# A change to a kernel

A Trainium2 kernel in Tile. Each change is traced through the code before it is run; then its result is given, and at the end why.

## The inputs

From the reference program:

~~~python
D_MODEL = 1024
BATCH = 1
SEQ = 512
DEPTH = 1
CTX_LEN = 256
GRID_W = 64
N_SUB = 3
N_MOD = 3 * N_SUB
FFN_HIDDEN = 2816
GLA_HEADS = 4
GLA_DK = 128
GLA_DV = 256
GLA_KEY = GLA_HEADS * GLA_DK
GLA_VAL = GLA_HEADS * GLA_DV
GLA_RANK = 16
GLA_TAU = 16.0
GLA_CHUNK = 64
LRU_WIDTH = 1024
LRU_BLOCKS = 8
LRU_BW = LRU_WIDTH // LRU_BLOCKS
LRU_C = 8.0
CONV_K = 4
EPS = 1e-6
IN_SIZES = (GLA_KEY, GLA_KEY, GLA_VAL, GLA_VAL, GLA_RANK, GLA_RANK,
            LRU_WIDTH, LRU_WIDTH, D_MODEL, D_MODEL)
IN_WIDTH = 2 * GLA_KEY + 2 * GLA_VAL + 2 * GLA_RANK + 2 * LRU_WIDTH + 2 * D_MODEL
kernel_name = "hybrid_gla_rglru_macaron_prefix_block"
_drawn_inputs = setup_inputs
def setup_inputs(seed: int = 0) -> dict:
    key = jax.random.key(seed)
    ks = jax.random.split(key, 32)
    nrm = jax.random.normal
    D = D_MODEL
    p = (jax.random.uniform(ks[25], (DEPTH, 2, LRU_WIDTH), minval=0.9, maxval=0.999)) ** (1.0 / LRU_C)
    return {
        "x": nrm(ks[0], (BATCH, SEQ, D)),
        "c": nrm(ks[1], (BATCH, D)),
        "ctx": nrm(ks[2], (BATCH, CTX_LEN, D)),
        "c_ctx": nrm(ks[3], (D,)),
        "w_ada": nrm(ks[4], (DEPTH, D, N_MOD * D)) * (0.5 * D ** -0.5),
        "b_ada": nrm(ks[5], (DEPTH, N_MOD * D)) * 0.02,
        "norm_w": 1.0 + 0.05 * nrm(ks[6], (DEPTH, N_SUB, D)),
        "ffn1_wi": nrm(ks[7], (DEPTH, D, 2 * FFN_HIDDEN)) * D ** -0.5,
        "ffn1_wo": nrm(ks[8], (DEPTH, FFN_HIDDEN, D)) * FFN_HIDDEN ** -0.5,
        "ffn2_wi": nrm(ks[9], (DEPTH, D, 2 * FFN_HIDDEN)) * D ** -0.5,
        "ffn2_wo": nrm(ks[10], (DEPTH, FFN_HIDDEN, D)) * FFN_HIDDEN ** -0.5,
        "w_in": nrm(ks[11], (DEPTH, D, IN_WIDTH)) * D ** -0.5,
        "gla_fup": nrm(ks[12], (DEPTH, 2, GLA_RANK, GLA_KEY)) * GLA_RANK ** -0.5,
        "gla_fb": nrm(ks[13], (DEPTH, 2, GLA_KEY)) * 0.1,
        "gla_norm_w": 1.0 + 0.05 * nrm(ks[14], (DEPTH, GLA_DV)),
        "conv_w": nrm(ks[15], (DEPTH, CONV_K, LRU_WIDTH)) * CONV_K ** -0.5,
        "conv_b": nrm(ks[16], (DEPTH, LRU_WIDTH)) * 0.02,
        "lru_wr": nrm(ks[17], (DEPTH, 2, LRU_BLOCKS, LRU_BW, LRU_BW)) * LRU_BW ** -0.5,
        "lru_br": nrm(ks[18], (DEPTH, 2, LRU_WIDTH)) * 0.02,
        "lru_wi": nrm(ks[19], (DEPTH, 2, LRU_BLOCKS, LRU_BW, LRU_BW)) * LRU_BW ** -0.5,
        "lru_bi": nrm(ks[20], (DEPTH, 2, LRU_WIDTH)) * 0.02,
        "lru_lam": jnp.log(p) - jnp.log1p(-p),
        "w_out_gla": nrm(ks[21], (DEPTH, GLA_VAL, D)) * GLA_VAL ** -0.5,
        "w_out_lru": nrm(ks[22], (DEPTH, LRU_WIDTH, D)) * LRU_WIDTH ** -0.5,
        "w_o": nrm(ks[23], (DEPTH, D, D)) * D ** -0.5,
        "final_norm_w": 1.0 + 0.05 * nrm(ks[24], (D,)),
    }
def setup_inputs(seed=0):
    import zlib
    import numpy as np
    out = dict(_drawn_inputs(seed))
    spreads = {}
    factors = {'gla_fup': 3.137,
     'gla_fb': 8.0,
     'gla_norm_w': 8.0,
     'lru_br': 64.0,
     'lru_bi': 37.34,
     'conv_b': 3.064}
    for name, (base, spread) in spreads.items():
        noise = np.random.default_rng([zlib.crc32(name.encode()), seed]).standard_normal(out[name].shape)
        drawn = base * np.exp(spread * noise) if base else spread * noise
        out[name] = __import__('jax').numpy.asarray(drawn.astype(out[name].dtype))
    for name, factor in factors.items():
        out[name] = (out[name] * factor).astype(out[name].dtype)
    return out
~~~

## The kernel

This version passes the check below. Parts that the changes do not touch are left out, as marked.

~~~python
from contextlib import ExitStack
from itertools import chain, cycle
import concourse.bass as bass
import concourse.tile as tile
from concourse import mybir
from concourse.masks import make_identity
from concourse._compat import with_exitstack
F32 = mybir.dt.float32
F32R = mybir.dt.float32r
I32 = mybir.dt.int32
AF = mybir.ActivationFunctionType
ALU = mybir.AluOpType
AX = mybir.AxisListType
PSUM = bass.MemoryType.PSUM
P = 128
D = 1024
KT = D // P
SEQ = 512
CTX = 256
TOK = SEQ + CTX
HID = 2816
HM = HID // P
HEADS = 4
DK = 128
DV = 256
CH = 64
TAU = 16.0
EPS = 1e-6
O_Q, O_K, O_V, O_G, O_FD, O_XL, O_YL, O_GA, O_GB = 0, 512, 1024, 2048, 3072, 3104, 4128, 5152, 6176
class Block:
# ... lines 31 to 40 left out
    def n(self, s):
        self.uid += 1
        return f"{s}_{self.uid}"
    def psum(self, pairs):
        self.banks.close()
        self.pairs = pairs
        pool = lambda n: self.banks.enter_context(self.tc.tile_pool(name=self.n("ps"), bufs=n, space=PSUM, reuse_waits="tile"))
        if pairs:
            self.ps = pool(pairs)
        self.pss = pool(8 - 2 * pairs)
    def big(self):
        return self.ps.tile([P, 1024], F32, tag="mm", name=self.n("mm"))
    def small(self):
        return self.pss.tile([P, 512], F32, tag="sm", name=self.n("sm"))
# ... lines 55 to 61 left out
    def load_raw(self, parts, kts):
        out = []
        for k in range(0, kts, 4):
# ... lines 65 to 67 left out
            at = 0
# ... lines 69 to 75 left out
        pool, bufs = next(self.piece_pools)
# ... lines 77 to 92 left out
    def grow(self, pool, slots, raws):
        self.rings.append((pool, slots, raws))
        self.room += slots
        self.piece_pools, self.raw_pools = (cycle([(r[0], r[k]) for r in self.rings for _ in range(r[k])]) for k in (1, 2))
# ... lines 97 to 102 left out
    def next_w(self):
        self.fetch()
        n, w = self.pending.pop(0)
        self.live.append(n)
        return w
    def done_w(self):
        self.room += self.live.pop(0)
        self.fetch()
    def piece_items(self, part):
        st = {}
# ... lines 113 to 122 left out
    def gemm(self, jobs, segs, kts=KT, order=None):
        nc = self.nc
        for kt in order or range(kts):
            for ps, w, c0, cols in jobs:
                for i in range(3):
                    wk = w[kt // 2][i // 2][:, kt % 2, c0 : c0 + cols]
                    for s0, width, x in segs:
                        xs = x(kt)[(0, 1, 0)[i]]
                        dst, d0 = (ps[s0 // 512], s0 % 512) if isinstance(ps, list) else (ps, s0)
                        nc.tensor.matmul(
                            dst[:cols, d0 : d0 + width], wk, xs,
                            start=(kt == 0 and i == 0), stop=(kt == kts - 1 and i == 2),
                        )
    def half_items(self, w, r0, c0):
        nc, st = self.nc, {}
# ... lines 138 to 178 left out
        add = lambda o, x, y: nc.vector.tensor_tensor(out=o, in0=x, in1=y, op=ALU.add)
# ... lines 180 to 209 left out
    def useg(self, s, t0=0, w=None):
        w = (SEQ, CTX)[s] if w is None else w
        hi, lo = ((self.ul_hi, self.ul_lo), (self.uc_hi, self.uc_lo))[s]
        return (s * SEQ + t0, w, lambda kt: (hi[:, kt, t0 : t0 + w], lo[:, kt, t0 : t0 + w]))
    @property
    def both(self):
        return [self.useg(0), self.useg(1)]
    @property
    def lat(self):
        return [self.useg(0)]
    def whole(self, eng, out, hi, lo):
        eng.tensor_tensor(out=out, in0=hi.bitcast(F32), in1=lo.bitcast(F32), op=ALU.add)
    def columns(self, g, parts):
# ... lines 223 to 225 left out
        rows = g.tile([n, P], F32, name=f"rows_{name}")
        cols = self.const.tile([P, n], F32, name=f"cols_{name}")
        at, out = 0, {}
# ... lines 229 to 237 left out
    def setup(self):
# ... lines 239 to 250 left out
        self.b_ada, self.nw = v["b_ada"], v["nw"]
# ... lines 252 to 262 left out
        self.mod = c.tile([P, 9, 2, KT], F32, name="mod")
# ... lines 264 to 285 left out
    def lru_scales(self):
# ... lines 287 to 305 left out
        N = 9
# ... lines 307 to 323 left out
    def ada_first(self, t):
        nc, g = self.nc, self.tmp
        raws = [self.ada_raw(c, t) for c in (1, 0)]
        ps = self.small()
        for kt in range(KT):
            nc.tensor.matmul(ps[:2, :256], self.cs[:, kt, :], raws[0][:, kt, :], start=kt == 0, stop=kt == KT - 1)
        rows = g.tile([4, 2, 256], F32, tag="arow", name=self.n("arow"), bufs=1)
# ... lines 331 to 334 left out
        ps = self.small()
        for kt in range(KT):
# ... lines 337 to 342 left out
        ps = self.small()
# ... lines 344 to 352 left out
    def ada_load(self, chunk, t, k, bufs=2):
# ... lines 354 to 359 left out
        for kt in range(2):
# ... lines 361 to 373 left out
    def ada_gate(self):
        nc, g = self.nc, self.tmp
        raws, parts, rows, cols = [], [], None, None
        for n in range(18):
            if 0 < n < 17:
                t, k = divmod(n - 1, 4)
                hi, lo = parts.pop(0)
                ps = self.small()
                for kt in range(2):
                    for i, w in enumerate((hi, lo)):
                        nc.tensor.matmul(ps[:4, :256], self.cs4[:, 2 * k + kt, :], w[:, kt * 256 : (kt + 1) * 256],
                                         start=kt == 0 and i == 0, stop=kt == 1 and i == 1)
                if k == 0:
                    if cols:
                        cols()
                    rows = [g.tile([P, 2, 256], F32, tag="acc", name=self.n("acc"), bufs=1),
                            g.tile([4, SEQ], F32, tag="ar", name=self.n("ar"), bufs=1).rearrange("p (k n) -> p k n", k=2)]
                nc.scalar.copy(rows[k // 2][:4, k % 2, :], ps[:4, :256])
                if k == 3:
                    cols = lambda t=t, rows=rows: self.gate_cols(t, rows)
            if n < 16:
                while len(raws) < 2 and n + len(raws) < 16:
                    raws.append(self.ada_load(2, *divmod(n + len(raws), 4)))
                parts.append(self.ada_split())
                self.split(*parts[-1], raws.pop(0).rearrange("p k n -> p (k n)"))
            if n == 17:
                cols()
            yield
    def gate_cols(self, t, rows):
        nc = self.nc
        ps = self.small()
        for j in range(2):
            for k in range(4):
                nc.tensor.matmul(ps[:, 2 * j : 2 * j + 2], rows[k // 2][:4, k % 2, j * P : (j + 1) * P], self.pairs4,
                                 start=k == 0, stop=k == 3)
        k0 = 2 * t
        for s in range(2):
            m = self.hg[:, s, k0 : k0 + 2]
            nc.vector.tensor_tensor(out=m, in0=ps[:, s:4:2], in1=self.b_ada[:, 2 * KT + k0 : 2 * KT + k0 + 2], op=ALU.add)
            nc.vector.tensor_scalar(out=m, in0=m, scalar1=0.5, scalar2=None, op0=ALU.mult)
    def ada_sum(self, acc, ns, dst, r0):
        nc, g = self.nc, self.tmp
        w = ns * 256
        hi, lo = acc
        ps = self.small()
        for s in range(ns):
            for i, x in enumerate((hi, lo)):
                nc.tensor.matmul(ps[:1, s * 256 : (s + 1) * 256], self.ones_r[:, 0:1], x[:, s * 256 : (s + 1) * 256], start=i == 0, stop=i == 1)
# ... lines 422 to 442 stand in the diff
            while pieces and len(raws) < bufs:
                raws.append(self.ada_load(*pieces.pop(0), bufs))
            return raws.pop(0)
        for n, (c, t) in enumerate(jobs):
# ... lines 447 to 453 stand in the diff
            w = ns * 256
            hi, lo = self.ada_split()
            self.split(hi[:, :w], lo[:, :w], acc.rearrange("p s n -> p (s n)")[:, :w])
            todo.append(lambda hi=hi, lo=lo, r0=2 * ns * n: self.ada_sum((hi, lo), ns, rows, r0))
            yield
        turn = self.setup_rest() if extra else None
        yield
        todo.pop()()
        yield
        if extra:
            turn()
            self.masks()
# ... lines 466 to 473 stand in the diff
    def modmul(self, i, s, k0=0, k1=KT):
        nc = self.nc
        a = self.amul[:, i, s, k0:k1]
        nc.vector.scalar_tensor_tensor(out=a, in0=self.mod[:, 3 * i + 1, s, k0:k1], scalar=1.0,
                                       in1=self.nw[:, i * KT + k0 : i * KT + k1], op0=ALU.add, op1=ALU.mult)
        nc.vector.tensor_scalar(out=a, in0=a, scalar1=-0.5, scalar2=None, op0=ALU.mult)
    def tt(self, shape, dt=F32):
        t = (self.tmpb or self.tmp).tile([P, self.tw], dt, tag="t", name=self.n("t"), bufs=self.tb)
# ... lines 482 to 485 left out
    def sq_acc(self, kt, s, t0=0, w=None):
        nc = self.nc
        w = (SEQ, CTX)[s] if w is None else w
        if kt == 0 and (s, t0) not in self.ssq:
            self.ssq[s, t0] = self.tmp.tile([P, w], F32, tag=f"ssq{s}_{t0}", name=self.n("ssq"), bufs=1)
# ... lines 491 to 498 left out
        ps = self.small()
        nc.tensor.matmul(ps[:, :w], self.ones, src, start=True, stop=True)
        self.rstd(ps[:, :w], w, mean, out)
    def log_exp(self, after=None):
# ... lines 503 to 507 left out
    def in_turn(self, ins):
        if self.turn is not None:
            self.tc.add_manual_dep(ins.ins, self.turn.ins.name,
                                   mybir.DependencyInfo(mybir.DependencyClass.NoSync, mybir.DependencyReason.DATA), reason="in_turn")
        self.turn = ins
# ... lines 513 to 521 left out
    def modulate(self, i, s, t0=0, w=None):
        w = (SEQ, CTX)[s] if w is None else w
        R = self.ssq[s, t0]
        self.rstd_bcast(R, w, D, R)
        for kt in range(KT):
            self.modulate_tile(i, s, kt, t0, w, R)
    paired = (0, 4, 1, 5, 2, 6, 3, 7)
    def modulate_tile(self, i, s, kt, t0, w, R, x=None):
# ... lines 530 to 536 left out
        if kt in ((2, 5, 7) if i else ()) and x is None:
# ... lines 538 to 574 left out
        for t0, n in ((0, 4), (4, 2)):
# ... lines 576 to 598 left out
    def ffn(self, i, first, tail, fillers, after, between, tail_pool):
        nc = self.nc
        ctx = i == 0
        W = TOK if ctx else SEQ
        N = W // 2
        bufs = max(k1 - k0 for k0, k1 in self.parts[i])
        fill = lambda: next(fillers, None)
        wide = lambda: self.wide(W)
        for k0, k1 in self.parts[i]:
# ... lines 608 to 611 left out
            def keep(s):
                acts.append([self.act.tile([P, W], F32R, tag="a" + k, name=self.n("a" + k), bufs=bufs) for k in "hl"])
# ... lines 614 to 622 left out
            def half_pair():
                ss = [silu(), silu()]
                at = lambda i, j: ss[i][:, j * N : (j + 1) * N]
                def gate(i, j, c=None):
                    if c is not None:
                        self.last_silu = nc.scalar.activation(c, c, AF.Silu)
                    return at(i, j)
# ... lines 630 to 645 left out
            last = k1 == HM
# ... lines 647 to 677 left out
        w, (lat, c) = self.start[n]
        for kt in kts:
# ... lines 680 to 689 left out
        for kt in range(4):
# ... lines 691 to 696 left out
        for kt in range(4):
            self.split(*self.T[0][kt], first[kt])
        self.half_operands(lambda k, t, kt: tuple(y[:, 4 * k + kt, t * N : (t + 1) * N] for y in (self.u_hi, self.u_lo)))
    def first_latent(self):
# ... lines 701 to 703 left out
        def products(n, segs, order=None):
# ... lines 705 to 711 left out
        def sums(kt):
            a, c = self.half_sums(kt, [self.x0[kt], self.x0[kt + 4]], [xs[kt], xs[kt + 4]])
            self.split(*self.T[0][kt], a)
            cs.append(c)
        for kt in self.paired:
# ... lines 717 to 720 left out
        for kt in range(1, 4):
            sums(kt)
        self.T[3] = [[self.x0p.tile([P, N], F32R, tag="x0", name=self.n("T3"), bufs=KT) for _ in range(2)] for _ in range(4)]
        for kt in range(4):
            self.split(*self.T[3][kt], cs[kt], "p")
        products(1, [self.useg(0, 0, N)])
        for n in range(2):
            products(n, [self.useg(0, N, N)], self.paired)
# ... lines 729 to 735 stand in the diff
        raw = tmp.tile([96, 2, 512], F32, tag="fur", name="fur", bufs=1)
        th = tmp.tile([96, 2, 512], F32R, tag="fut", name="fut", bufs=1)
        self.fu = self.gx.tile([96, 2, 512], F32R, name="fu")
# ... lines 739 to 744 left out
        nc.vector.tensor_tensor(out=self.fu[64:96], in0=raw[64:96], in1=th[64:96].bitcast(F32), op=ALU.subtract)
    def fd_weights(self):
        nc = self.nc
        raw = self.load_raw([(self.a["w_in"][0], 0, O_FD, 32)] * 3, KT)
        out = []
        for k in range(0, KT, 2):
            h, l = (t.rearrange("p (k n) -> p k n", k=2) for t in self.ring())
# ... lines 752 to 765 stand in the diff
        for s0, w in ((0, SEQ), (SEQ, CTX)):
            nc.tensor.matmul(ps[:, s0 : s0 + w], self.fu[:, d, hd * DK : (hd + 1) * DK], self.x3[:, s0 : s0 + w], start=True, stop=True)
        fb = self.fb[:, d * HEADS + hd : d * HEADS + hd + 1]
        e = g.tile([P, TOK], F32, tag="lg_e", name=self.n("lge"), bufs=1)
        b = g.tile([P, TOK], F32, tag="lg_b", name=self.n("lgb"), bufs=2)
        nc.scalar.activation(e, ps[:, :TOK], AF.Abs, bias=fb)
        nc.vector.tensor_scalar(out=b, in0=ps[:, :TOK], scalar1=fb, scalar2=0.0, op0=ALU.add, op1=ALU.min)
        nc.scalar.activation(e, e, AF.Exp, scale=-1.0)
        nc.scalar.activation(e, e, AF.Ln, bias=1.0)
        nc.vector.tensor_tensor(out=b, in0=b, in1=e, op=ALU.subtract)
        if d == 0:
            nc.vector.tensor_tensor_scan(out=b, data0=self.cmask[:, :TOK], data1=b, initial=0.0, op0=ALU.mult, op1=ALU.add)
        else:
            nc.vector.tensor_tensor_scan(out=b[:, ::-1], data0=self.cmask[:, 1 : TOK + 1][:, ::-1], data1=b[:, ::-1], initial=0.0,
                                         op0=ALU.mult, op1=ALU.add)
        return b
    def decays(self, d, b, q, k):
        nc, g = self.nc, self.tmp
        NP = TOK // P
# ... lines 785 to 788 left out
        nc.vector.tensor_tensor(out=f[:, 2, :], in0=f[:, 1, :], in1=f[:, 0, :], op=ALU.subtract)
        e = g.tile([P, 3, NP], F32, tag="de", name=self.n("de"), bufs=2)
        nc.vector.tensor_tensor(out=b.rearrange("p (n c) -> p n c", c=P), in0=b.rearrange("p (n c) -> p n c", c=P),
                                in1=f[:, 0, :, None].to_broadcast([P, NP, P]), op=ALU.subtract)
        nc.scalar.activation(e, f, AF.Exp, scale=1.0 / TAU)
        km = g.tile([P, TOK], F32, tag="km", name=self.n("km"), bufs=2)
        qm = self.tmpb.tile([P, SEQ], F32, tag="qm", name=self.n("qm"), bufs=2)
        nc.scalar.activation(km, b, AF.Exp, scale=-1.0 / TAU)
        nc.scalar.activation(qm, b[:, :SEQ], AF.Exp, scale=1.0 / TAU)
# ... lines 798 to 818 stand in the diff
        w = self.next_w()
        v = self.tmpb.tile([P, 6, DV], F32, tag="v", name=self.n("v"), bufs=1)
        for t in range(6):
            ps = self.small()
# ... lines 823 to 827 left out
            nc.scalar.copy(v[:, t, :], ps[:, :DV])
        self.done_w()
        return v
    def gla_g(self, ps=None):
        nc, g = self.nc, self.tmp
        gs = self.tmpb.tile([P, 2, SEQ], F32, tag="gs", name=self.n("gs"), bufs=1)
        if ps is None:
            w = self.next_w()
        for e in range(2):
            if ps is None:
                p = self.big()
                self.gemm([(p, w, e * P, P)], self.lat)
            else:
                p = ps[e]
            ins = nc.scalar.activation(gs[:, e, :], p[:, :SEQ], AF.Silu)
        if ps is None:
            self.done_w()
        self.log_exp(ins)
        return gs
    def gla_inner(self, dec, v):
        nc, g = self.nc, self.tmp
        order = [[4, 5, 0, 1, 2], [5, 4, 3, 2, 1]]
# ... lines 850 to 858 left out
        for d in range(2):
            qm, km, _ = dec[d]
# ... lines 861 to 863 left out
        pm = self.tmpb.tile([P, 4, P], F32, tag="pm", name=self.n("pm"), bufs=1)
        nc.scalar.copy(pm.rearrange("p a b -> p (a b)"), sc[:, SEQ : 2 * SEQ])
        nc.vector.copy_predicated(pm, self.jmask[:, None, :].to_broadcast([P, 4, P]), sc[:, :SEQ].rearrange("p (a b) -> p a b", b=P))
        states = [{}, {}]
        cur = [None, None]
        for n in range(5):
            for d in range(2):
                p = order[d][n]
                eb, ee = (dec[d][2][:, i, p : p + 1] for i in (1, 2))
                ps = self.small()
                nc.tensor.matmul(ps[:, :DV], kt_[d][:, n, :], v[:, p, :], start=True, stop=True)
                s = g.tile([P, DV], F32, tag=f"st{d}", name=self.n("st"), bufs=2)
                if cur[d] is None:
# ... lines 877 to 882 left out
                if n >= 1:
                    nxt = order[d][n + 1] if n < 4 else (3, 0)[d]
                    sm = self.tmpb.tile([P, DV], F32, tag=f"sm{d}", name=self.n("smid"), bufs=4)
# ... lines 886 to 892 stand in the diff
            t = slice(p * P, (p + 1) * P)
            for e in range(2):
                dst = o[:, e * SEQ + p * P : e * SEQ + (p + 1) * P]
                es = slice(e * P, (e + 1) * P)
                nc.tensor.matmul(dst, v[:, p, es], pm[:, p, :], start=True, stop=False)
                for d in range(2):
                    nc.tensor.matmul(dst, states[d][p][:, es], dec[d][0][:, t], start=False, stop=d == 1)
        sq, s1 = self.tt([SEQ]), self.tt([SEQ])
# ... lines 901 to 912 stand in the diff
        nc.vector.memset(self.cmask, 1.0)
        nc.vector.memset(self.cmask[:, 0 : TOK + 1 : P], 0.0)
# ... lines 915 to 939 stand in the diff
        self.split(hi, lo, src)
        return hi, lo
# ... lines 942 to 966 stand in the diff
        nc, g = self.nc, self.tmp
        raw = g.tile([P, 4, P], F32, tag="gwr", name=self.n("gwr"), bufs=1)
        hi = g.tile([P, 4, P], F32R, tag="gwh", name=self.n("gwh"), bufs=1)
# ... lines 970 to 974 left out
    def conv(self, ps, b):
        nc, g = self.nc, self.tmp
        xc = g.tile([P, TOK], F32, tag="xc", name=self.n("xc"), bufs=2)
        w = lambda j: self.cw[:, j * KT + b : j * KT + b + 1]
        nc.scalar.activation(xc, ps[:, :TOK], AF.Identity, bias=self.cb[:, b : b + 1], scale=w(2))
        rows = SEQ // CH
        for j in (0, 1, 3):
            o = j - 2
            a0, a1 = max(0, -o), max(0, o)
            for x, y in ((ps[:, :SEQ].rearrange("p (r t) -> p r t", t=CH), xc[:, :SEQ].rearrange("p (r t) -> p r t", t=CH)),
                         (ps[:, SEQ:TOK].rearrange("p (r t) -> p r t", r=1), xc[:, SEQ:TOK].rearrange("p (r t) -> p r t", r=1))):
# ... lines 986 to 1010 left out
    def lru_decay(self, blocks):
        nc, g = self.nc, self.tmp
        st = []
# ... lines 1014 to 1026 left out
    def lru_scan(self, b, st):
# ... lines 1028 to 1032 left out
        (rf, uf, hf), (rb, ub, hb) = st
        scan = lambda o, a, u, init: nc.vector.tensor_tensor_scan(out=o, data0=a, data1=u, initial=init, op0=ALU.mult, op1=ALU.add)
        scan(hf[:, SEQ:TOK], rf[:, SEQ:TOK], uf[:, SEQ:TOK], 0.0)
        scan(hf[:, :SEQ], rf[:, :SEQ], uf[:, :SEQ], hf[:, TOK - 1 : TOK])
        scan(hb[:, ::-1], rb[:, ::-1], ub[:, ::-1], 0.0)
        nc.vector.tensor_tensor(out=hf[:, :SEQ], in0=hf[:, :SEQ], in1=hb[:, :SEQ], op=ALU.add)
    def gate_a(self, w, m):
        nc = self.nc
        ps = self.big()
        self.gemm([(ps, w, m % 2 * P, P)], self.lat)
        s = self.tmp.tile([P, SEQ], F32, tag="sga", name=self.n("sga"), bufs=1)
        self.in_turn(nc.scalar.activation(s, ps[:, :SEQ], AF.Sigmoid))
        nc.vector.tensor_tensor(out=self.zg[m], in0=self.zg[m], in1=s, op=ALU.mult)
    def lru_in(self, t):
        w = self.next_w()
        out = []
        for j in range(2):
            ps = self.big()
            self.gemm([(ps, w, j * P, P)], self.both)
# ... lines 1052 to 1058 stand in the diff
            wa = self.next_w()
            gates = []
            for j in range(2):
# ... lines 1062 to 1103 stand in the diff
                lo = self.mix.tile([P, SEQ], F32R, tag="g", name=f"ml{m}", bufs=KT)
                self.split(hi, lo, s)
                out.append((hi, lo))
# ... lines 1107 to 1116 stand in the diff
        for t0 in (0, SEQ // 2):
            w = SEQ // 2
            sl = slice(t0, t0 + w)
            segs = [(t0, w, lambda kt: (mg[kt][0][:, sl], mg[kt][1][:, sl]))]
            for t in range(4):
                w_ = self.next_w()
                ps = [self.small(), self.small()]
                if t == 0 and t0 == 0:
                    self.gemm([(ps[j], w_, j * P, P) for j in range(2)], segs)
                for j in range(2):
                    m = 2 * t + j
                    if t or t0:
                        self.gemm([(ps[j], w_, j * P, P)], segs)
# ... lines 1130 to 1135 stand in the diff
                    self.x0 = [self.x0p.tile([P, w], F32, tag="x0", name=self.n("x0"), bufs=KT) for _ in range(KT)]
                    for kt in range(KT):
                        self.whole(nc.gpsimd, self.x0[kt], self.ul_hi[:, kt, :w], self.ul_lo[:, kt, :w])
            if t0 == 0:
                self.ssq[0, w] = self.x0p.tile([P, w], F32, name="ssq_2")
# ... lines 1141 to 1144 left out
    def finish(self, s, t0, w):
        nc, g = self.nc, self.tmp
        n = w // P
        ps = self.small()
# ... lines 1149 to 1173 left out
    def all_items(self):
        a = self.a
        w_in = a["w_in"][0]
        item = self.tile_item
        it = []
        it += self.ffn_items(0, a["ffn1_wi"][0], a["ffn1_wo"][0])
        for hd in range(HEADS):
            it.append(item([(w_in, 0, O_Q + hd * DK, DK), (w_in, 0, O_K + hd * DK, DK)]))
            g = item([(w_in, 0, O_G + hd * DV, DV)])
            v = item([(w_in, 0, O_V + hd * DV, DV)])
            it += [g, (4, self.fd_weights), v] if hd == 0 else [v, g]
        for t in range(4):
            it.append(item([(a["w_out_gla"][0], 0, t * 256, 256)]))
        it.append(item([(w_in, 0, O_XL, 256)]))
        for t in range(4):
# ... lines 1189 to 1200 stand in the diff
        it += self.ffn_items(2, a["ffn2_wi"][0], a["ffn2_wo"][0])
        return it
    def run(self, ctx, dump=None):
        nc, tc = self.nc, self.tc
        dump = dump or (lambda *k: None)
        pool = lambda name: tc.tile_pool(name=name, bufs=1, reuse_waits="tile")
        right = ctx.enter_context(ExitStack())
        rpool = lambda name: right.enter_context(tc.tile_pool(name=name, bufs=1, reuse_waits="tile", side="right"))
        self.ssq = {}
        self.turn = self.tmpb = None
# ... lines 1211 to 1216 stand in the diff
        with pool("ws") as self.sp, pool("ctxp") as cp:
            self.h_c = cp.tile([P, KT, CTX], F32, name="h_c")
            N = TOK // 2
            up = rpool("u1")
            self.u_hi, self.u_lo = (up.tile([P, KT, TOK], F32R, name="u_" + k) for k in ("hi", "lo"))
            self.ul_hi, self.ul_lo, self.uc_hi, self.uc_lo = (
                u[:, :, c] for c in (slice(0, SEQ), slice(SEQ, TOK)) for u in (self.u_hi, self.u_lo))
            self.sums = 4
            with pool("load") as self.tmp:
                self.setup()
                with tc.tile_pool(name="araw", bufs=1, reuse_waits="tile", side="right") as self.ap:
                    with tc.tile_pool(name="xin", bufs=1, reuse_waits="tile", side="right") as xp:
                        R = self.load_tokens(xp)
                    self.start = {}
                    for t in range(4):
                        rows = self.ada_first(t)
# ... lines 1233 to 1236 left out
                        self.ada_turn(t, rows)
                        for kt in (2 * t, 2 * t + 1):
                            self.modulate_tile(0, 0, kt, 0, SEQ, R[:, :SEQ])
                            self.modulate_tile(0, 1, kt, 0, CTX, R[:, SEQ:])
                tp = rpool("sums1")
# ... lines 1242 to 1244 left out
                self.start_both(1, (0, 1, 2, 3))
            with pool("act1") as self.act, ExitStack() as st:
                self.tmp = st.enter_context(pool("ffn1"))
                def tail_pool():
# ... lines 1249 to 1292 stand in the diff
            self.T = [[[self.tmp.tile([P, N], F32R, name=f"T{k}{kt}{j}") for j in "hl"] for kt in range(4)] for k in range(3)] + [None]
            self.sp, self.sums = self.tmp, 6
            self.tw = N
            self.ffn(2, self.first_latent, [(0, 0, N), (0, N, N)], iter(()), self.last_norm, self.finish, lambda: None)
_NAMES = ["x", "c", "ctx", "c_ctx", "w_ada", "b_ada", "norm_w", "ffn1_wi", "ffn1_wo", "ffn2_wi", "ffn2_wo",
          "w_in", "gla_fup", "gla_fb", "gla_norm_w", "conv_w", "conv_b", "lru_wr", "lru_br", "lru_wi",
          "lru_bi", "lru_lam", "w_out_gla", "w_out_lru", "w_o", "final_norm_w"]
@with_exitstack
def kernel_body(ctx: ExitStack, tc: tile.TileContext, *args: bass.AP):
    Block(ctx, tc, dict(zip(_NAMES + ["out"], args))).run(ctx)
_INS = _NAMES
_OUTS = [((1, 512, 1024), "float32")]
def kernel(**inputs):
# ... lines 1306 to 1311 left out
    arrays, args = {}, []
    for name in _INS:
        a = _np.ascontiguousarray(inputs[name])
        arrays[f"in_{name}_dram"] = a
        args.append(nc.dram_tensor(f"in_{name}_dram", a.shape, _mybir.dt.from_np(a.dtype), kind="ExternalInput").ap())
    for i, (shape, dtype) in enumerate(_OUTS):
        dt = _mybir.dt.from_np(_np.dtype(dtype))
        args.append(nc.dram_tensor(f"out_{i}_dram", shape, dt, kind="ExternalOutput").ap())
# ... lines 1320 to 1324 left out
~~~

## The check

Each version is built for the chip and then run in the instruction-level simulator with its race detector on. The run must end, and the outputs must be finite and agree with the reference within bounds. A version can fail by a data race, a semaphore race, a deadlock, NaN or inf, wrong values, a read of memory that it has not written, or a refusal by the build. The simulator fills memory that was never written with NaN and refuses most reads of bytes that still belong to an earlier tile. Tile gives a tile its slot at its first write; tiles of one tag take their slots in the order in which the code first writes them, while other ready work may be reordered; a deadlock over slots is found when the kernel is built.

## Change 1, to the kernel above

~~~diff
--- before.py
+++ after.py
@@ -422,21 +422,21 @@
         row = g.tile([4, SEQ], F32, tag="ar", name=self.n("ar"), bufs=1)[:1, :w]
         nc.scalar.copy(row, ps[:1, :w])
         nc.sync.dma_start(out=dst[r0 : r0 + 2 * ns, :], in_=row.rearrange("o (r n) -> o r n", n=P))
-    def ada_cols(self, chunks, ns, rows):
-        nc = self.nc
-        n = 8 * ns * len(chunks)
+    def ada_cols(self, jobs, ns, rows):
+        nc = self.nc
+        n = 2 * ns * len(jobs)
         ps = self.small()
         nc.tensor.transpose(ps[:, :n], rows, self.ident[:n, :n])
-        for i, c in enumerate(chunks):
-            v = ps[:, 8 * ns * i : 8 * ns * (i + 1)].rearrange("p (t s j) -> p t s j", s=ns, j=2)
+        for i, (c, t) in enumerate(jobs):
+            k = c * KT + 2 * t
             for s in range(ns):
-                nc.vector.tensor_tensor(out=self.mod[:, c, s, :].rearrange("p (t j) -> p t j", j=2), in0=v[:, :, s, :],
-                                        in1=self.b_ada[:, c * KT : (c + 1) * KT].rearrange("p (t j) -> p t j", j=2), op=ALU.add)
-    def ada_rest(self, chunks, extra=None, bufs=2):
-        nc, g = self.nc, self.tmp
-        ns = 2 if chunks[0] < 5 else 1
-        rows = g.tile([8 * ns * len(chunks), P], F32, name=self.n("rows"))
-        jobs = [(c, t) for c in chunks for t in range(4)]
+                at = 2 * ns * i + 2 * s
+                nc.vector.tensor_tensor(out=self.mod[:, c, s, 2 * t : 2 * t + 2], in0=ps[:, at : at + 2],
+                                        in1=self.b_ada[:, k : k + 2], op=ALU.add)
+    def ada_rest(self, jobs, extra=None, bufs=2):
+        nc, g = self.nc, self.tmp
+        ns = 2 if jobs[0][0] < 5 else 1
+        rows = g.tile([2 * ns * len(jobs), P], F32, name=self.n("rows"))
         pieces = [(c, t, k) for c, t in jobs for k in range(4)]
         raws, todo = [], []
         def piece():
@@ -447,7 +447,7 @@
             acc = g.tile([P, 2, 256], F32, tag="acc", name=self.n("acc"), bufs=1)
             for k in range(4):
                 self.ada_mul(piece(), acc, ns, k)
-                if k == 2 and todo:
+                if k == 3 and todo:
                     todo.pop()()
                 if k < 3:
                     yield
@@ -466,8 +466,12 @@
             self.lru_scales()
         yield
         yield
-        self.ada_cols(chunks, ns, rows)
-        for c in chunks:
+        self.ada_cols(jobs, ns, rows)
+        for c, t in jobs:
+            if t < 3:
+                continue
+            if c == 8:
+                nc.vector.tensor_scalar(out=self.hg[:, 0, :], in0=self.mod[:, 8, 0, :], scalar1=0.5, scalar2=None, op0=ALU.mult)
             if c % 3 == 1:
                 for s in range(ns):
                     self.modmul(c // 3, s)
@@ -729,7 +733,6 @@
             self.done_w()
         self.ssq = {}
         self.half_operands(lambda k, t, kt: tuple(y[:, 4 * k + kt, t * N : (t + 1) * N] for y in (self.ul_hi, self.ul_lo)))
-        nc.vector.tensor_scalar(out=self.hg[:, 0, :], in0=self.mod[:, 8, 0, :], scalar1=0.5, scalar2=None, op0=ALU.mult)
         return out
     def gate_weights(self, tmp):
         nc = self.nc
@@ -752,14 +755,6 @@
             self.split(h[:, :, :96], l[:, :, :96], raw[k // 4][:, k % 4 : k % 4 + 2, :96])
             out.append((h, l))
         return out
-    def fd_proj(self):
-        nc = self.nc
-        ps = self.big()
-        self.gemm([(ps, self.next_w(), 0, 96)], self.both)
-        self.done_w()
-        self.x3 = self.gx.tile([96, TOK], F32R, name="x3")
-        nc.scalar.copy(self.x3, ps[:96, :TOK])
-        nc.vector.tensor_tensor(out=self.x3[32:64], in0=ps[32:64, :TOK], in1=self.x3[32:64].bitcast(F32), op=ALU.subtract)
     def log_gate(self, hd, d):
         nc, g = self.nc, self.tmp
         ps = self.big()
@@ -798,21 +793,16 @@
         nc.vector.tensor_tensor(out=km, in0=km, in1=k, op=ALU.mult)
         nc.vector.tensor_tensor(out=qm, in0=qm, in1=q, op=ALU.mult)
         return qm, km, e
-    def gla_q(self, w, ps=None):
-        nc, g = self.nc, self.tmp
-        if ps is None:
-            ps = self.big()
-            self.gemm([(ps, w, 0, P)], self.lat)
-        q = g.tile([P, SEQ], F32, tag="q", name=self.n("q"), bufs=1)
-        nc.scalar.mul(q, ps[:, :SEQ], DK ** -0.5)
+    def gla_q(self, ps):
+        q = self.tmp.tile([P, SEQ], F32, tag="q", name=self.n("q"), bufs=1)
+        self.nc.scalar.mul(q, ps[:, :SEQ], DK ** -0.5)
         return q
-    def gla_k(self, w):
-        nc, g = self.nc, self.tmp
-        ps = self.big()
-        self.gemm([(ps, w, P, P)], self.both)
-        self.done_w()
-        k = g.tile([P, TOK], F32, tag="k", name=self.n("k"), bufs=1)
-        nc.scalar.copy(k, ps[:, :TOK])
+    def gla_k(self, ps):
+        k = self.tmp.tile([P, TOK], F32, tag="k", name=self.n("k"), bufs=1)
+        at = 0
+        for p, w in zip(ps, (TOK,) if len(ps) == 1 else (SEQ, CTX)):
+            self.nc.scalar.copy(k[:, at : at + w], p[:, :w])
+            at += w
         return k
     def gla_v(self):
         nc, g = self.nc, self.tmp
@@ -886,7 +876,7 @@
                     nc.vector.tensor_scalar(out=sm, in0=s, scalar1=dec[d][2][:, 0, nxt : nxt + 1], scalar2=None, op0=ALU.mult)
                     states[d][nxt] = sm
         return pm, states
-    def gla_outer(self, hd, dec, v, gs, pm, states):
+    def gla_outer(self, hd, dec, v, gs, pm, states, meanwhile=iter(())):
         nc = self.nc
         o = self.big()
         for p in range(4):
@@ -901,12 +891,29 @@
         nc.scalar.activation(sq, o[:, :SEQ], AF.Square)
         nc.scalar.activation(s1, o[:, SEQ : 2 * SEQ], AF.Square)
         nc.vector.tensor_tensor(out=sq, in0=sq, in1=s1, op=ALU.add)
+        next(meanwhile, None)
         R = self.tt([SEQ])
         self.rstd_bcast(sq, SEQ, DV, R)
+        next(meanwhile, None)
         for e in range(2):
             nc.vector.tensor_tensor(out=gs[:, e, :], in0=gs[:, e, :], in1=R, op=ALU.mult)
             nc.vector.scalar_tensor_tensor(out=self.zg[2 * hd + e], in0=o[:, e * SEQ : (e + 1) * SEQ], scalar=self.gnw2[:, e : e + 1],
                                            in1=gs[:, e, :], op0=ALU.mult, op1=ALU.mult)
+    def gla_first(self):
+        w, wg = self.next_w(), self.next_w()
+        q, k, kc, fd, fdc, *g = (self.small() for _ in range(7))
+        self.gemm([(q, w, 0, P), (k, w, P, P)], self.lat)
+        self.modulate(1, 1)
+        self.gemm([(g[j], wg, j * P, P) for j in range(2)], self.lat)
+        ctx = [(0, *self.useg(1)[1:])]
+        self.gemm([(kc, w, P, P)], ctx)
+        self.done_w()
+        self.done_w()
+        w = self.next_w()
+        self.gemm([(fd, w, 0, 96)], self.lat)
+        self.gemm([(fdc, w, 0, 96)], ctx)
+        self.done_w()
+        self.head0 = q, (k, kc), g, (fd, fdc)
     def gla(self):
         nc = self.nc
         self.cmask = self.gx.tile([P, TOK + 2], F32, name="cmask")
@@ -915,25 +922,34 @@
         self.gnw2 = self.gx.tile([P, 2], F32, name="gnw2")
         nc.vector.tensor_scalar(out=self.gnw2, in0=self.gnw, scalar1=-0.5, scalar2=None, op0=ALU.mult)
         for hd in range(HEADS):
-            w = self.next_w()
             if hd == 0:
-                wg = self.next_w()
-                ps = [self.big() for _ in range(3)]
-                self.gemm([(ps[0], w, 0, P), (ps[1], wg, 0, P), (ps[2], wg, P, P)], self.lat)
+                q, k, gs, fd = self.head0
+                q, k, gs = self.gla_q(q), self.gla_k(k), self.gla_g(gs)
+                self.x3 = self.gx.tile([96, TOK], F32R, name="x3")
+                for ps, t0, w in zip(fd, (0, SEQ), (SEQ, CTX)):
+                    nc.scalar.copy(self.x3[:, t0 : t0 + w], ps[:96, :w])
+                    nc.vector.tensor_tensor(out=self.x3[32:64, t0 : t0 + w], in0=ps[32:64, :w],
+                                            in1=self.x3[32:64, t0 : t0 + w].bitcast(F32), op=ALU.subtract)
+                self.psum(3)
+            else:
+                w = self.next_w()
+                ps = self.big()
+                self.gemm([(ps, w, 0, P)], self.lat)
+                q = self.gla_q(ps)
+                ps = self.big()
+                self.gemm([(ps, w, P, P)], self.both)
                 self.done_w()
-                q = self.gla_q(w, ps[0])
-                gs = self.gla_g(ps[1:])
-                self.fd_proj()
-            else:
-                q = self.gla_q(w)
-            k = self.gla_k(w)
+                k = self.gla_k([ps])
             bs = [self.log_gate(hd, d) for d in range(2)]
             dec = [self.decays(d, bs[d], q, k) for d in range(2)]
             v = self.gla_v()
             pm, states = self.gla_inner(dec, v)
             if hd:
                 gs = self.gla_g()
-            self.gla_outer(hd, dec, v, gs, pm, states)
+            args = hd, dec, v, gs, pm, states
+            if hd < HEADS - 1:
+                self.gla_outer(*args)
+        return args
     def split_tile(self, tag, src, n=KT):
         hi = self.tmp.tile([P, SEQ], F32R, tag=tag + "h", name=self.n(tag), bufs=n)
         lo = self.tmp.tile([P, SEQ], F32R, tag=tag + "l", name=self.n(tag), bufs=n)
@@ -942,25 +958,40 @@
     def split_tiles(self, src, tag):
         out = [self.split_tile(tag, src[kt]) for kt in range(KT)]
         return [(0, SEQ, lambda kt: out[kt])]
+    def y_first(self, args):
+        self.yp = []
+        def meanwhile():
+            self.zs = [self.split_tile("zs", z) for z in self.zg[:6]]
+            w = self.next_w()
+            self.yp += [(w, 0, self.big()), (w, 1, self.big())]
+            self.y_products(self.yp, range(2))
+            yield
+            self.y_products(self.yp, range(2, 6))
+            w = self.next_w()
+            self.yp += [(w, 0, self.small()), (w, 1, None)]
+            self.y_products(self.yp[2:3], range(6))
+            yield
+        self.gla_outer(*args, meanwhile())
+        self.zs += [self.split_tile("zs", z) for z in self.zg[6:]]
+        self.y_products(self.yp[:2], (6, 7))
+        self.y_products(self.yp[2:3], (6, 7))
+    def y_products(self, jobs, order=None):
+        self.gemm([(ps, w, j * P, P) for w, j, ps in jobs], [(0, SEQ, lambda kt: self.zs[kt])], order=order)
     def y_gla(self, fillers):
         nc = self.nc
-        segs = self.split_tiles(self.zg, "zs")
-        for t in range(4):
-            w = self.next_w()
-            if t == 0:
-                ps = [self.big(), self.big()]
-                self.gemm([(ps[j], w, j * P, P) for j in range(2)], segs)
-            for j in range(2):
-                m = 2 * t + j
-                if t:
-                    p = self.big()
-                    self.gemm([(p, w, j * P, P)], segs)
-                else:
-                    p = ps[j]
-                nc.scalar.copy(self.zg[m], p[:, :SEQ])
-                for _ in range(5):
-                    next(fillers, None)
-            self.done_w()
+        for m in range(KT):
+            if m >= 4 and m % 2 == 0:
+                w = self.next_w()
+                self.yp += [(w, 0, None), (w, 1, None)]
+            w, j, ps = self.yp[m]
+            if ps is None:
+                ps = self.big()
+                self.y_products([(w, j, ps)])
+            nc.scalar.copy(self.zg[m], ps[:, :SEQ])
+            if j:
+                self.done_w()
+            for _ in range(5):
+                next(fillers, None)
         for _ in fillers:
             pass
     def lru_gate_w(self, blk):
@@ -1052,7 +1083,7 @@
             out.append(self.conv(ps, 2 * t + j))
         self.done_w()
         return out
-    def lru(self):
+    def lru(self, after):
         nc = self.nc
         xs = self.lru_in(0)
         for t in range(4):
@@ -1062,42 +1093,55 @@
                 gates.append(self.lru_gates(2 * t + j, xs[j][1], xs[j][2]))
                 self.gate_a(wa, 2 * t + j)
             self.done_w()
+            if t == 3:
+                self.gate_b(True)
+                self.gate_b(True)
             st = self.lru_decay([(2 * t + j, xs[j][0], gates[j]) for j in range(2)])
             if t < 3:
                 xs = self.lru_in(t + 1)
+            if t == 2:
+                after()
             for j in range(2):
                 self.lru_scan(2 * t + j, st[2 * j : 2 * j + 2])
-            w = self.next_w()
+            self.lru_y(t)
+            if t == 3:
+                self.gate_b(True)
             for j in range(2):
-                b = 2 * t + j
-                ps = self.big()
-                self.gemm([(ps, w, j * P, P)], self.lat)
-                self.in_turn(nc.scalar.activation(self.zl[b], ps[:, :SEQ], AF.Gelu_apprx_tanh))
-                nc.vector.tensor_tensor(out=self.zl[b], in0=st[2 * j][2][:, :SEQ], in1=self.zl[b], op=ALU.mult)
-            self.done_w()
+                z = self.zl[2 * t + j]
+                nc.vector.tensor_tensor(out=z, in0=st[2 * j][2][:, :SEQ], in1=z, op=ALU.mult)
+    def lru_y(self, t):
+        w = self.next_w()
+        for j in range(2):
+            ps = self.big()
+            self.gemm([(ps, w, j * P, P)], self.lat)
+            self.in_turn(self.nc.scalar.activation(self.zl[2 * t + j], ps[:, :SEQ], AF.Gelu_apprx_tanh))
+        self.done_w()
+    def gate_b(self, whole=False):
+        nc = self.nc
+        w = self.next_w()
+        for j in range(2):
+            ps = self.big()
+            self.gemm([(ps, w, j * P, P)], self.lat)
+            s = self.sg.tile([P, SEQ], F32, tag="sgb", name=self.n("sgb"), bufs=6)
+            if whole:
+                nc.scalar.copy(s, ps[:, :SEQ])
+            else:
+                self.last_sig = nc.scalar.activation(s, ps[:, :SEQ], AF.Sigmoid)
+            self.sb.append(s)
+        self.done_w()
     def merge(self, fillers):
         nc, g = self.nc, self.tmp
-        out, sb = [], []
-        def gate():
-            w = self.next_w()
-            for j in range(2):
-                ps = self.big()
-                self.gemm([(ps, w, j * P, P)], self.lat)
-                s = g.tile([P, SEQ], F32, tag="sgb", name=self.n("sgb"), bufs=4)
-                self.last_sig = nc.scalar.activation(s, ps[:, :SEQ], AF.Sigmoid)
-                sb.append(s)
-            self.done_w()
-        gate()
         segs = self.split_tiles(self.zl, "zs")
+        for s in self.sb:
+            self.in_turn(nc.scalar.activation(s, s, AF.Sigmoid))
+        out = []
         for t in range(4):
-            if t < 3:
-                gate()
             w = self.next_w()
             for j in range(2):
                 m = 2 * t + j
                 ps = self.big()
                 self.gemm([(ps, w, j * P, P)], segs)
-                s = sb[m]
+                s = self.sb[m]
                 nc.vector.tensor_tensor(out=s, in0=s, in1=ps[:, :SEQ], op=ALU.mult)
                 nc.vector.tensor_tensor(out=s, in0=self.zg[m], in1=s, op=ALU.add)
                 hi = self.zp.tile([P, SEQ], F32R, tag="z", name=f"mh{m}", bufs=KT)
@@ -1107,10 +1151,12 @@
                 for _ in range(5):
                     next(fillers, None)
             self.done_w()
+            if t == 0:
+                self.gate_b()
         for _ in fillers:
             pass
         return out
-    def out_proj(self, mg):
+    def out_proj(self, mg, fillers):
         nc, g = self.nc, self.tmp
         self.log_exp(self.last_sig)
         self.ssq = {}
@@ -1130,6 +1176,8 @@
                     h = self.h_l[:, m, sl]
                     nc.vector.scalar_tensor_tensor(out=h, in0=ps[j][:, sl], scalar=self.mod[:, 5, 0, m : m + 1], in1=h, op0=ALU.mult, op1=ALU.add)
                     self.sq_acc(m, 0, t0, w)
+                    for _ in range(1 + j):
+                        next(fillers, None)
                 self.done_w()
                 if t0 and t == 0:
                     self.modulate(2, 0, 0, w)
@@ -1189,12 +1237,14 @@
             it.append(item([(w_in, 0, O_GA + t * 256, 256)]))
             if t < 3:
                 it.append(item([(w_in, 0, O_XL + (t + 1) * 256, 256)]))
+            if t == 3:
+                it += [item([(w_in, 0, O_GB + k * 256, 256)]) for k in range(2)]
             it.append(item([(w_in, 0, O_YL + t * 256, 256)]))
-        it.append(item([(w_in, 0, O_GB, 256)]))
+        it.append(item([(w_in, 0, O_GB + 512, 256)]))
         for t in range(4):
-            if t < 3:
-                it.append(item([(w_in, 0, O_GB + (t + 1) * 256, 256)]))
             it.append(item([(a["w_out_lru"][0], 0, t * 256, 256)]))
+            if t == 0:
+                it.append(item([(w_in, 0, O_GB + 768, 256)]))
         for _ in range(2):
             for t in range(4):
                 it.append(item([(a["w_o"][0], 0, t * 256, 256)]))
@@ -1211,6 +1261,7 @@
         self.tw, self.tb = SEQ, 2
         self.h_l = self.pers.tile([P, KT, SEQ], F32, name="h_l")
         self.hg = self.const.tile([P, 2, KT], F32, name="hg")
+        ada = lambda c, t, n: [(c + k // 4, k % 4) for k in range(t, t + n)]
         self.psum(0)
         self.stream(self.all_items())
         self.grow(ctx.enter_context(pool("ring1")), 6, 3)
@@ -1249,44 +1300,52 @@
                     st.close()
                     right.close()
                     up, self.ucp = rpool("ul"), ExitStack()
+                    self.grow(rpool("ring2"), 2, 1)
                     cp = self.ucp.enter_context(tc.tile_pool(name="uc", bufs=1, reuse_waits="tile", side="right"))
                     self.ul_hi, self.ul_lo = (up.tile([P, KT, SEQ], F32R, name="ul_" + k) for k in ("hi", "lo"))
                     self.uc_hi, self.uc_lo = (cp.tile([P, KT, CTX], F32R, name="uc_" + k) for k in ("hi", "lo"))
                     self.tmp = st.enter_context(pool("ffn1t"))
                     self.tw, self.tb = SEQ, 4
-                rest = chain(self.ada_gate(), self.ada_rest((3, 4), True))
+                rest = chain(self.ada_gate(), self.ada_rest(ada(3, 0, 8), True))
                 def first():
                     self.sums_both()
                     return g, self.start_both(1, (4, 5, 6, 7))
                 self.ffn(0, first, [(0, 0, SEQ), (1, 0, CTX)], rest, self.sq_acc,
-                         lambda s, t0, w: self.modulate(1, s), tail_pool)
+                         lambda s, t0, w: self.gla_first() if s else self.modulate(1, 0), tail_pool)
                 dump("h1", self.h_l, self.h_c)
-        self.psum(3)
-        self.grow(ctx.enter_context(pool("ring2")), 2, 1)
         with pool("mix") as self.mix:
             self.zg = [self.mix.tile([P, SEQ], F32, tag="g", name=f"zg{k}", bufs=KT) for k in range(KT)]
             with pool("glax") as self.gx:
                 with pool("fuw") as fuw:
                     self.gate_weights(fuw)
-                with pool("gla") as self.tmp, pool("glab") as self.tmpb:
-                    self.gla()
-                self.tmpb = None
+                side = lambda name: tc.tile_pool(name=name, bufs=1, reuse_waits="tile", side="right")
+                with ExitStack() as st:
+                    with side("glab") as self.tmpb:
+                        with pool("gla") as self.tmp:
+                            last = self.gla()
+                        self.tmp = st.enter_context(pool("yg"))
+                        self.y_first(last)
+                    self.tmpb = None
+                    with side("ada") as self.tmp:
+                        self.y_gla(self.ada_rest(ada(5, 0, 6), bufs=6))
             dump("zg", *self.zg)
-            with pool("yg") as self.tmp:
-                self.y_gla(self.ada_rest((5, 6), bufs=6))
             with pool("zlp") as zp:
                 self.zl = [zp.tile([P, SEQ], F32, tag="z", name=f"zl{k}", bufs=KT) for k in range(KT)]
                 self.zp = zp
+                self.sb, sg = [], ExitStack()
+                def after():
+                    self.ucp.close()
+                    self.sg = sg.enter_context(side("sg"))
                 with pool("lru") as self.tmp:
-                    self.lru()
+                    self.lru(after)
                 dump("zl", *self.zl)
-                self.ucp.close()
+                with pool("mrg") as self.tmp:
+                    mg = self.merge(self.ada_rest(ada(6, 2, 6), bufs=6))
+                sg.close()
                 self.x0p = rpool("x0")
-                with pool("mrg") as self.tmp:
-                    mg = self.merge(self.ada_rest((7, 8), bufs=6))
                 self.psum(0)
                 with pool("outp") as self.tmp:
-                    self.out_proj(mg)
+                    self.out_proj(mg, self.ada_rest(ada(8, 0, 4), bufs=4))
                     dump("h2", self.h_l)
         with pool("act2") as self.act, pool("ffn2") as self.tmp:
             N = SEQ // 2
~~~

### Trace

1. The diff, in its order.
- `ada_cols` and `ada_rest` take (chunk, t) jobs; `rows` becomes `[2*ns*len(jobs), P]`.
- `todo.pop()()` moves from k == 2 to k == 3.
- The write of `hg[:,0,:]` moves from the latent start into `ada_rest`.
- `fd_proj` goes; `gla_q`/`gla_k` take PSUM tiles; new `gla_first` holds seven `sm` banks into `gla`, which then calls `psum(3)`.
- `gla_outer` gains `meanwhile`; head 3's call moves to `y_first`, after pool "gla" closes.
- `y_products` is new and `y_gla` is rewritten; zs is in "yg".
- `lru` gains `after`, `lru_y` and early `gate_b`; `sgb` has 6 slots in side pool "sg".
- `merge` applies Sigmoid in place to six tiles.
- `out_proj` runs fillers; the item order changes.
- ring2 moves to the right side, inside `tail_pool`; pools glab and ada go right.

2. Row indices of the ada jobs. `ada_sum` writes `dst[r0 : r0+2*ns]` with r0 = 2*ns*n, and the row splits as 2s + j. The new read is `at = 2*ns*i + 2*s`, two columns. For ns = 2, job 0, s = 1: rows 2, 3 and columns 2, 3. Middle job i = 5, (4,1): r0 = 20, at = 20 or 22, into `mod[:,4,s,2:4]` with bias at 34. Last i = 7: 28..31 of 32. For ns = 1 and six jobs, n = 12; the last is 10, 11. The transpose has a 12-partition input and `ident[:12,:12]`. Indices agree.

3. Does every chunk get computed before its reader? `ada(3,0,8)` gives chunks 3 and 4; `ada(5,0,6)` gives 5, (6,0), (6,1); `ada(6,2,6)` gives (6,2), (6,3) and 7; `ada(8,0,4)` gives 8. `modmul` runs only at t == 3, so for chunk 7 after all of its columns are written. Chunk 5 is read in `out_proj`, after `y_gla` drains. `modulate(2, ...)` in `out_proj` needs 6 and 7, drained by `merge`.

4. `out_proj` has no drain, so are there enough calls? Four jobs give 16 yields, then one, one, and two before `ada_cols`: 20. Call 21 runs `ada_cols` and writes `hg`. The loops call 1 + 2 = 3 per t, eight times: 24. Call 21 falls in the second half at t = 2, j = 1. `mod[:,8]` and `hg` are therefore written before ffn 2. The removed `hg` line has its replacement, and ffn 0, which reads the old hg, is emitted earlier, so the overwrite is ordered by the tile's history.

5. The k == 3 move. Trip n: four muls, then the sum of n−1 reads the old hi/lo, then `ada_split` and `split` write new ones. The old pair is still read before the new one is first written in code order. The sum does not touch `acc`. Even one buffer would suffice.

6. `gla_first` and PSUM. q, k, kc, fd, fdc, g0, g1 are seven tiles. First writes: q and k, then `modulate(1,1)`'s temporary bank, then g0, g1, kc, fd, fdc. With 8 small banks, two are held at the temporary, and seven at the end. Which layout `ffn` has at its tail is left out; `psum(0)` is the last printed call. `self.psum(3)` follows all seven readers in code: `gla_q`, `gla_k`, `gla_g` and the x3 loop. Each tile has its own bank, so no group's start flag clears another's bits; per the Trainium skill's PSUM page that clearing spans the whole 2 KiB bank.

7. Its operands. `useg(1)[1:]` is (256, lambda), giving segment (0, 256, lambda): kc lands in columns 0..255, and `gla_k` copies it to k[:, 512:768]. x3 uses t0 = 0 and 512 likewise. The subtract starts all operands at partition 32, with one PSUM input. Latent products read ul, written by `modulate(1,0)` in the s = 0 call; ctx products follow `modulate(1,1)`.

8. Weight order in gla: qk, g, fd, then v. `gla_first` takes w, wg, then fd; `gla_v` takes v. Heads 1 to 3 take qk, v, g. This matches the items.
Can w and wg both be resident? The printed fd item counts 4 slots and rings hold 6 + 2. With ring2 grown earlier, eight consecutive pieces after the reset cover six ring1 and two ring2 slots. `tile_item`'s count and the position of ffn's last `done_w` relative to `between` are left out, so a shortage cannot be shown.

9. Head 3 after pool "gla" is closed: does `gla_outer` read freed bytes? It reads v, gs, pm, qm (`dec[d][0]`) and `sm` states. All are `self.tmpb` tiles, in glab, still open. `e`, `km` and `st` come from `g`, but `gla_outer` never reads them. States: d = 0 fills 0,1,2,3 and d = 1 fills 3,2,1,0, four tiles with bufs=4 each. `tt` picks tmpb. Closed by `t = (self.tmpb or self.tmp).tile`.

10. `y_first`. o plus two yp tiles is three bigs, of three. First writes come in order: o, y0, y1. `meanwhile` trip 1 splits zg[0..5], finished by heads 0..2, and does kt 0, 1 with start at kt == 0. Trip 2 does 2..5, then the small tile's 0..5; `rstd_bcast`'s bank is separate, of two small. zg[6], zg[7] come after, then kt 6, 7 with stop at kt == 7. Each order is nonempty, so `order or range(kts)` never falls back to eight. Finding: every accumulation is complete.

11. `y_gla`. m = 0, 1 use bigs, done_w at 1; m = 2 uses the small; m = 3 has None, takes a big and runs kt 0..7 while w is live; done_w. m = 4 and 6 take next weights. The fillers' small tiles have one bank until m = 2's copy, which waits on none of them. zg[m] is overwritten after zs holds its split. The `ada_rest` generator binds `self.tmp` at its first next, when that is "ada".

12. lru order of weights: XL0; GA0, XL1, YL0; and so on; GA3, GB0, GB1, YL3, GB2; then out_lru 0, GB3, out_lru 1..3. Code: `gate_b` twice after wa at t = 3, `lru_y(3)`, `gate_b`, merge t = 0, `gate_b`. Same list.

13. "sg" opens in `after` at t == 2, following `lru_in(3)`, the last `self.both` use. uc is 16 KiB; sgb is 6 × 2 KiB = 12 KiB, so it fits. Right stack: ul, ring2, uc; glab and ada have closed, so uc is top.
sgb tiles 7 and 8 take slots whose readers (m = 0, 1) are already emitted. `sb` has 6 entries at m = 0, 1 and 8 from m = 2. `last_sig` is set by the non-whole call before `out_proj` reads it.

14. Pool nesting elsewhere. yg is entered on `st` inside glax on the left; ada closes before it, on the other side. x0 opens after `sg.close()`. Space at the ffn tail grows by ring2's two slots and a raw piece; no total can be formed from the printed lines. Outp also gains ada scratch, but zs and mrg are gone by then.

15. Weighing. No printed line shows a fault. Open risks: space at the ffn tail with ring2 added, and ffn's hidden tail, where banks or weight slots could run short and end in a refusal or a slot deadlock. The riskiest new access is head 3's `gla_outer` after "gla" closes, closed by `qm = self.tmpb.tile(...)` and its fellow tmpb tiles. The forecast is a pass.

Verdict before the run: it passes the check (chance of passing: 77 in 100).

### Result

The version passed the check.

## Why change 1 passed

A near version was refused by the build:

~~~text
ValueError: Not enough space for pool "sg" with 8 kb per partition, max_allocated=0 in MemoryType.SB. There was 7.90625 kb per partition left
  Pool allocated at kernel.py:1333
  line 1374, in kernel: kernel_body(tc, *args)
~~~

From that version to this one (the hunks that bear on the fault; 8 others are left out):

~~~diff
--- before.py
+++ after.py
@@ -1103,4 +1105,6 @@
                 self.lru_scan(2 * t + j, st[2 * j : 2 * j + 2])
             self.lru_y(t)
+            if t == 3:
+                self.gate_b(True)
             for j in range(2):
                 z = self.zl[2 * t + j]
@@ -1119,5 +1123,5 @@
             ps = self.big()
             self.gemm([(ps, w, j * P, P)], self.lat)
-            s = self.sg.tile([P, SEQ], F32, tag="sgb", name=self.n("sgb"), bufs=4)
+            s = self.sg.tile([P, SEQ], F32, tag="sgb", name=self.n("sgb"), bufs=6)
             if whole:
                 nc.scalar.copy(s, ps[:, :SEQ])
@@ -1145,8 +1149,8 @@
                 self.split(hi, lo, s)
                 out.append((hi, lo))
-                for _ in range(7):
+                for _ in range(5):
                     next(fillers, None)
             self.done_w()
-            if t < 2:
+            if t == 0:
                 self.gate_b()
         for _ in fillers:
@@ -1330,5 +1336,4 @@
                 def after():
                     self.ucp.close()
-                    self.x0p = rpool("x0")
                     self.sg = sg.enter_context(side("sg"))
                 with pool("lru") as self.tmp:
@@ -1336,9 +1341,10 @@
                 dump("zl", *self.zl)
                 with pool("mrg") as self.tmp:
-                    mg = self.merge(self.ada_rest((6, 7), bufs=6))
+                    mg = self.merge(self.ada_rest(ada(6, 2, 6), bufs=6))
                 sg.close()
+                self.x0p = rpool("x0")
                 self.psum(0)
                 with pool("outp") as self.tmp:
-                    self.out_proj(mg, self.ada_rest((8,), bufs=4))
+                    self.out_proj(mg, self.ada_rest(ada(8, 0, 4), bufs=4))
                     dump("h2", self.h_l)
         with pool("act2") as self.act, pool("ffn2") as self.tmp:
~~~

The easiest place to break is SBUF space on the right side once `after` runs inside `lru`. There `self.ucp.close()` frees `uc_hi` and `uc_lo`: 2 × 8 × 256 × 4 bytes = 16 KiB per partition. The passing version opens only "sg" in its place, 6 × 2 KiB = 12 KiB. It opens `self.x0p = rpool("x0")` only after `sg.close()`.

The near version opened "x0" first, in the same `after`. "x0" holds eight 1 KiB slots and the 1 KiB `ssq_2`, so at least 9 KiB by the printed tiles. Its "sg" had `bufs=4`, the 8 KiB in the message, and 7.90625 KiB was left. If "x0" is 9 KiB, 16.90625 KiB would be free without it, which covers today's 12 KiB. With "x0" still first, today's six buffers would have missed by more than four did. The rule, that pools open together must fit in the partition, comes from the message; the sizes come from the code.

The larger "sg" holds the third early `gate_b(True)`. Its last two `sgb` tiles reuse slots after m = 0 and 1 are merged, because the fourth call stands under `if t == 0:`.

Head 3's late `gla_outer` is safe because v, gs, pm, qm and `sm` are `self.tmpb` tiles.

On a chip. No chip run of this version is shown, and a pass in the simulator leaves that open.

The trace in hindsight. The forecast was right. Step 13 decided it: 16 KiB freed by "uc" against 12 KiB for "sgb", with step 14 adding that "x0" opens after `sg.close()`. Neither step sized "x0" or said that this order is what makes "sg" fit. Recounted and correct: call 21 of 24 in step 4, the rows in step 2, the weight order in step 12. Steps 6, 8 and 14 left open the banks, weight slots and space at the tail of the first `ffn`, all on left-out lines. The pass settles these for the build and simulator: ring2 fits there and no slot deadlock arises.

To carry over. When a change opens a pool in space that another pool has just freed, add up every pool opened there together, and check whether one whose first use comes later can open after the short-lived one closes.
